# Ordering the GpSimd engine's setup fills ahead of its bf16 casts in the windowed-attention stage (heads1)

A Trainium2 kernel in raw Bass, reviewed for correctness before it was run.

## The reference

~~~python
import jax, jax.numpy as jnp
from jax import lax
import numpy as np
D_MODEL = 1024
BATCH = 1
SEQ = 1024
DEPTH = 2
GRID_W = 64
CTX_LEN = 256
N_MOD = 6
EPS = 1e-6
ROPE_BASE = 10000.0
QBLK = 128
NEG_INF = -1e30
A_HEADS = 12
A_NOPE = 64
A_ROPE = 32
A_QK = A_NOPE + A_ROPE
A_V = 64
A_Q_LORA = 256
A_KV_LORA = 128
A_IN = A_Q_LORA + A_KV_LORA + A_ROPE
B_GROUPS = 4
B_GDIM = 64
B_WIDTH = B_GROUPS * B_GDIM
EVEN_IN = A_IN + B_WIDTH
EVEN_MIX = A_HEADS * A_V + B_WIDTH
C_HEADS = 12
C_KV_HEADS = 4
C_GROUP = C_HEADS // C_KV_HEADS
C_HDIM = 64
C_WINDOW = 128
C_QW = C_HEADS * C_HDIM
C_KW = C_KV_HEADS * C_HDIM
D_GROUPS = 4
D_GDIM = 64
D_WIDTH = D_GROUPS * D_GDIM
D_WINDOWS = (2, 4, 8, 16)
ODD_IN = C_QW + 2 * C_KW + D_WIDTH
ODD_MIX = C_QW + D_WIDTH
D_FF = 2816
CONV_W = 3
N_EVEN = (DEPTH + 1) // 2
N_ODD = DEPTH // 2
kernel_name = 'hybrid_mla_fnet_swa_pool_dit'
def rmsnorm(x, g):
    xf = x.astype(jnp.float32)
    y = xf * lax.rsqrt(jnp.mean(xf * xf, axis=-1, keepdims=True) + EPS)
    return (y * g.astype(jnp.float32)).astype(x.dtype)
def modulate(u, shift, scale):
    return u * (1 + scale) + shift
def axial_rope_tables(rows, rot_dim, dtype):
    n_freq = rot_dim // 4
    inv = ROPE_BASE ** (-jnp.arange(n_freq, dtype=jnp.float32) / n_freq)
    row = jnp.broadcast_to(jnp.arange(rows, dtype=jnp.float32)[:, None], (rows, GRID_W)).reshape(-1)
    col = jnp.broadcast_to(jnp.arange(GRID_W, dtype=jnp.float32)[None, :], (rows, GRID_W)).reshape(-1)
    ang = jnp.concatenate([row[:, None] * inv, col[:, None] * inv], axis=-1)
    return jnp.cos(ang).astype(dtype), jnp.sin(ang).astype(dtype)
def apply_rope(x, cos, sin):
    h = x.shape[-1] // 2
    x1, x2 = x[..., :h], x[..., h:]
    cs, sn = cos[None, :, None, :], sin[None, :, None, :]
    return jnp.concatenate([x1 * cs - x2 * sn, x1 * sn + x2 * cs], axis=-1)
def attend_grouped(q, k, v, scale, sink=None):
    s = jnp.einsum('bqkgd,bskd->bkgqs', q, k).astype(jnp.float32) * scale
    if sink is not None:
        sk = jnp.broadcast_to(sink.astype(jnp.float32)[None, :, :, None, None], s.shape[:-1] + (1,))
        s = jnp.concatenate([s, sk], axis=-1)
    p = jax.nn.softmax(s, axis=-1)[..., :k.shape[1]].astype(v.dtype)
    return jnp.einsum('bkgqs,bskd->bqkgd', p, v)
def latent_dense_attention(q, k, v, k_ctx, v_ctx, scale):
    B, L, H, dq = q.shape
    nb = L // QBLK
    n_ctx = k_ctx.shape[1]
    qb = jnp.moveaxis(q.reshape(B, nb, QBLK, H, dq), 1, 0)
    def block(qi):
        s = jnp.concatenate([jnp.einsum('bqhd,bchd->bhqc', qi, k_ctx),
                             jnp.einsum('bqhd,bkhd->bhqk', qi, k)], axis=-1).astype(jnp.float32) * scale
        p = jax.nn.softmax(s, axis=-1).astype(v.dtype)
        return (jnp.einsum('bhqc,bchd->bqhd', p[..., :n_ctx], v_ctx)
                + jnp.einsum('bhqk,bkhd->bqhd', p[..., n_ctx:], v))
    o = lax.map(block, qb)
    return jnp.moveaxis(o, 0, 1).reshape(B, L, -1)
def window_attention(q, k, v, k_ctx, v_ctx, sink, scale):
    B, L = q.shape[:2]
    nb = L // QBLK
    n_ctx = k_ctx.shape[1]
    span = 3 * QBLK
    pad = ((0, 0), (QBLK, QBLK), (0, 0), (0, 0))
    k_pad, v_pad = jnp.pad(k, pad), jnp.pad(v, pad)
    qb = jnp.moveaxis(q.reshape((B, nb, QBLK) + q.shape[2:]), 1, 0)
    rel = jnp.arange(span)[None, :] - QBLK - jnp.arange(QBLK)[:, None]
    band = jnp.abs(rel) <= C_WINDOW
    sink_col = jnp.broadcast_to(sink.astype(jnp.float32)[None, :, :, None, None], (B, C_KV_HEADS, C_GROUP, QBLK, 1))
    def block(args):
        i, qi = args
        start = i * QBLK
        ki = lax.dynamic_slice_in_dim(k_pad, start, span, axis=1)
        vi = lax.dynamic_slice_in_dim(v_pad, start, span, axis=1)
        key_pos = start - QBLK + jnp.arange(span)
        valid = band & ((key_pos >= 0) & (key_pos < L))[None, :]
        s_ctx = jnp.einsum('bqkgd,bckd->bkgqc', qi, k_ctx).astype(jnp.float32) * scale
        s_win = jnp.einsum('bqkgd,bskd->bkgqs', qi, ki).astype(jnp.float32) * scale
        s_win = jnp.where(valid, s_win, NEG_INF)
        p = jax.nn.softmax(jnp.concatenate([s_ctx, s_win, sink_col], axis=-1), axis=-1).astype(v.dtype)
        return (jnp.einsum('bkgqc,bckd->bqkgd', p[..., :n_ctx], v_ctx)
                + jnp.einsum('bkgqs,bskd->bqkgd', p[..., n_ctx:n_ctx + span], vi))
    o = lax.map(block, (jnp.arange(nb), qb))
    return jnp.moveaxis(o, 0, 1).reshape(B, L, C_QW)
def fourier_mix(u, w_f):
    B, L, _ = u.shape
    z = u.reshape(B, L, B_GROUPS, B_GDIM).astype(jnp.float32)
    z = jnp.fft.fft2(z, axes=(1, 3), norm='ortho').real.astype(u.dtype)
    return jnp.einsum('blgc,gcd->blgd', z, w_f).reshape(B, L, B_WIDTH)
def multiscale_pool(u, w_p, p_scale):
    B, L, _ = u.shape
    z = u.reshape(B, L, D_GROUPS, D_GDIM).astype(jnp.float32)
    cs = jnp.concatenate([jnp.zeros((B, 1, D_GROUPS, D_GDIM), jnp.float32), jnp.cumsum(z, axis=1)], axis=1)
    t = jnp.arange(L)[:, None]
    half = jnp.asarray(D_WINDOWS, jnp.int32)[None, :] // 2
    lo = jnp.clip(t - half, 0, L)
    hi = jnp.clip(t + half, 0, L)
    grp = jnp.arange(D_GROUPS)[None, :]
    win_sum = cs[:, hi, grp, :] - cs[:, lo, grp, :]
    mean = win_sum / (hi - lo).astype(jnp.float32)[None, :, :, None]
    pooled = (mean - z).astype(u.dtype)
    y = jnp.einsum('blgc,gcd->blgd', pooled, w_p).reshape(B, L, D_WIDTH)
    return y * p_scale
def mla_keys_values(h, ckv_g, w_ukv, k_g):
    B, L, _ = h.shape
    ckv = h[..., A_Q_LORA:A_Q_LORA + A_KV_LORA]
    k_rope = h[..., A_Q_LORA + A_KV_LORA:A_IN]
    kv = (rmsnorm(ckv, ckv_g) @ w_ukv).reshape(B, L, A_HEADS, A_NOPE + A_V)
    k = jnp.concatenate([kv[..., :A_NOPE], jnp.broadcast_to(k_rope[:, :, None, :], (B, L, A_HEADS, A_ROPE))], axis=-1)
    return rmsnorm(k, k_g), kv[..., A_NOPE:]
def mla_queries(h, cq_g, w_uq, q_g):
    B, L, _ = h.shape
    q = (rmsnorm(h[..., :A_Q_LORA], cq_g) @ w_uq).reshape(B, L, A_HEADS, A_QK)
    return rmsnorm(q, q_g)
def rope_tail(x, cos, sin):
    return jnp.concatenate([x[..., :A_NOPE], apply_rope(x[..., A_NOPE:], cos, sin)], axis=-1)
def even_mixer(u_ctx, u_lat, w_in, cq_g, ckv_g, w_uq, w_ukv, q_g, k_g, w_f, w_out, cos, sin, ctx_out):
    scale = A_QK ** -0.5
    B, L, _ = u_lat.shape
    h_ctx = u_ctx @ w_in
    h_lat = u_lat @ w_in
    k_ctx, v_ctx = mla_keys_values(h_ctx, ckv_g, w_ukv, k_g)
    k_lat, v_lat = mla_keys_values(h_lat, ckv_g, w_ukv, k_g)
    q_lat = rope_tail(mla_queries(h_lat, cq_g, w_uq, q_g), cos, sin)
    k_lat = rope_tail(k_lat, cos, sin)
    o_lat = latent_dense_attention(q_lat, k_lat, v_lat, k_ctx, v_ctx, scale)
    y_lat = jnp.concatenate([o_lat, fourier_mix(h_lat[..., A_IN:], w_f)], axis=-1) @ w_out
    y_ctx = None
    if ctx_out:
        Bc, C, _ = u_ctx.shape
        q_ctx = mla_queries(h_ctx, cq_g, w_uq, q_g)[:, :, :, None, :]
        o_ctx = attend_grouped(q_ctx, k_ctx, v_ctx, scale).reshape(Bc, C, -1)
        y_ctx = jnp.concatenate([o_ctx, fourier_mix(h_ctx[..., A_IN:], w_f)], axis=-1) @ w_out
    return y_ctx, y_lat
def gqa_keys_values(h, k_g):
    B, L, _ = h.shape
    k = rmsnorm(h[..., C_QW:C_QW + C_KW].reshape(B, L, C_KV_HEADS, C_HDIM), k_g)
    v = h[..., C_QW + C_KW:C_QW + 2 * C_KW].reshape(B, L, C_KV_HEADS, C_HDIM)
    return k, v
def gqa_queries(h, q_g):
    B, L, _ = h.shape
    return rmsnorm(h[..., :C_QW].reshape(B, L, C_HEADS, C_HDIM), q_g)
def odd_mixer(u_ctx, u_lat, w_in, q_g, k_g, sink, w_p, p_scale, w_out, cos, sin, ctx_out):
    scale = C_HDIM ** -0.5
    B, L, _ = u_lat.shape
    h_ctx = u_ctx @ w_in
    h_lat = u_lat @ w_in
    k_ctx, v_ctx = gqa_keys_values(h_ctx, k_g)
    k_lat, v_lat = gqa_keys_values(h_lat, k_g)
    q_lat = apply_rope(gqa_queries(h_lat, q_g), cos, sin).reshape(B, L, C_KV_HEADS, C_GROUP, C_HDIM)
    k_lat = apply_rope(k_lat, cos, sin)
    o_lat = window_attention(q_lat, k_lat, v_lat, k_ctx, v_ctx, sink, scale)
    y_lat = jnp.concatenate([o_lat, multiscale_pool(h_lat[..., C_QW + 2 * C_KW:], w_p, p_scale)], axis=-1) @ w_out
    y_ctx = None
    if ctx_out:
        Bc, C, _ = u_ctx.shape
        q_ctx = gqa_queries(h_ctx, q_g).reshape(Bc, C, C_KV_HEADS, C_GROUP, C_HDIM)
        o_ctx = attend_grouped(q_ctx, k_ctx, v_ctx, scale, sink).reshape(Bc, C, C_QW)
        y_ctx = jnp.concatenate([o_ctx, multiscale_pool(h_ctx[..., C_QW + 2 * C_KW:], w_p, p_scale)], axis=-1) @ w_out
    return y_ctx, y_lat
def conv_ffn(u, w_up, conv_w, conv_b, w_down):
    h = u @ w_up
    hp = jnp.pad(h, ((0, 0), (1, 1), (0, 0)))
    h = hp[:, :-2] * conv_w[0] + hp[:, 1:-1] * conv_w[1] + hp[:, 2:] * conv_w[2] + conv_b
    return (jax.nn.silu(h[..., :D_FF]) * h[..., D_FF:]) @ w_down
def setup_inputs(seed: int = 0) -> dict:
    key = jax.random.key(seed)
    ks = iter(jax.random.split(key, 32))
    D = D_MODEL
    def nrm(shape, scale):
        return jax.random.normal(next(ks), shape, jnp.float32) * scale
    def gain(shape):
        return 1.0 + nrm(shape, 0.02)
    return {
        'x': nrm((BATCH, SEQ, D), 1.0),
        'c': nrm((BATCH, D), 1.0),
        'ctx': nrm((BATCH, CTX_LEN, D), 1.0),
        'c_ctx': nrm((D,), 1.0),
        'mod_w': nrm((DEPTH, D, N_MOD * D), 0.5 * D ** -0.5),
        'mod_b': nrm((DEPTH, N_MOD * D), 0.01),
        'norm1_g': gain((DEPTH, D)),
        'norm2_g': gain((DEPTH, D)),
        'mla_w_in': nrm((N_EVEN, D, EVEN_IN), D ** -0.5),
        'mla_cq_g': gain((N_EVEN, A_Q_LORA)),
        'mla_ckv_g': gain((N_EVEN, A_KV_LORA)),
        'mla_w_uq': nrm((N_EVEN, A_Q_LORA, A_HEADS * A_QK), A_Q_LORA ** -0.5),
        'mla_w_ukv': nrm((N_EVEN, A_KV_LORA, A_HEADS * (A_NOPE + A_V)), A_KV_LORA ** -0.5),
        'mla_q_g': gain((N_EVEN, A_QK)),
        'mla_k_g': gain((N_EVEN, A_QK)),
        'fnet_w': nrm((N_EVEN, B_GROUPS, B_GDIM, B_GDIM), B_GDIM ** -0.5),
        'even_w_out': nrm((N_EVEN, EVEN_MIX, D), EVEN_MIX ** -0.5),
        'win_w_in': nrm((N_ODD, D, ODD_IN), D ** -0.5),
        'win_q_g': gain((N_ODD, C_HDIM)),
        'win_k_g': gain((N_ODD, C_HDIM)),
        'win_sink': nrm((N_ODD, C_KV_HEADS, C_GROUP), 0.5),
        'pool_w': nrm((N_ODD, D_GROUPS, D_GDIM, D_GDIM), D_GDIM ** -0.5),
        'pool_scale': 0.5 + nrm((N_ODD, D_WIDTH), 0.1),
        'odd_w_out': nrm((N_ODD, ODD_MIX, D), ODD_MIX ** -0.5),
        'ffn_up': nrm((DEPTH, D, 2 * D_FF), D ** -0.5),
        'ffn_conv_w': nrm((DEPTH, CONV_W, 2 * D_FF), CONV_W ** -0.5),
        'ffn_conv_b': nrm((DEPTH, 2 * D_FF), 0.01),
        'ffn_down': nrm((DEPTH, D_FF, D), D_FF ** -0.5),
    }
def reference(x, c, ctx, c_ctx, mod_w, mod_b, norm1_g, norm2_g,
              mla_w_in, mla_cq_g, mla_ckv_g, mla_w_uq, mla_w_ukv, mla_q_g, mla_k_g, fnet_w, even_w_out,
              win_w_in, win_q_g, win_k_g, win_sink, pool_w, pool_scale, odd_w_out,
              ffn_up, ffn_conv_w, ffn_conv_b, ffn_down):
    rows = x.shape[1] // GRID_W
    cos_a, sin_a = axial_rope_tables(rows, A_ROPE, x.dtype)
    cos_w, sin_w = axial_rope_tables(rows, C_HDIM, x.dtype)
    h_ctx = ctx
    for i in range(DEPTH):
        ctx_out = i < DEPTH - 1
        j = i // 2
        m_lat = jnp.split((jax.nn.silu(c) @ mod_w[i] + mod_b[i])[:, None, :], N_MOD, axis=-1)
        m_ctx = jnp.split(jax.nn.silu(c_ctx) @ mod_w[i] + mod_b[i], N_MOD, axis=-1)
        u_lat = modulate(rmsnorm(x, norm1_g[i]), m_lat[0], m_lat[1])
        u_ctx = modulate(rmsnorm(h_ctx, norm1_g[i]), m_ctx[0], m_ctx[1])
        if i % 2 == 0:
            y_ctx, y_lat = even_mixer(u_ctx, u_lat, mla_w_in[j], mla_cq_g[j], mla_ckv_g[j], mla_w_uq[j], mla_w_ukv[j],
                                      mla_q_g[j], mla_k_g[j], fnet_w[j], even_w_out[j], cos_a, sin_a, ctx_out)
        else:
            y_ctx, y_lat = odd_mixer(u_ctx, u_lat, win_w_in[j], win_q_g[j], win_k_g[j], win_sink[j],
                                     pool_w[j], pool_scale[j], odd_w_out[j], cos_w, sin_w, ctx_out)
        x = x + m_lat[2] * y_lat
        x = x + m_lat[5] * conv_ffn(modulate(rmsnorm(x, norm2_g[i]), m_lat[3], m_lat[4]),
                                    ffn_up[i], ffn_conv_w[i], ffn_conv_b[i], ffn_down[i])
        if ctx_out:
            h_ctx = h_ctx + m_ctx[2] * y_ctx
            h_ctx = h_ctx + m_ctx[5] * conv_ffn(modulate(rmsnorm(h_ctx, norm2_g[i]), m_ctx[3], m_ctx[4]),
                                                ffn_up[i], ffn_conv_w[i], ffn_conv_b[i], ffn_down[i])
    return x
_drawn_inputs = setup_inputs
def setup_inputs(seed=0):
    import zlib
    import numpy as np
    out = dict(_drawn_inputs(seed))
    spreads = {}
    factors = {'ctx': 3.727,
     'mod_b': 4.363,
     'norm1_g': 8.0,
     'norm2_g': 6.51,
     'mla_cq_g': 8.0,
     'mla_ckv_g': 8.0,
     'mla_q_g': 8.0,
     'mla_k_g': 8.0,
     'win_q_g': 8.0,
     'win_k_g': 8.0,
     'win_sink': 8.0,
     'pool_scale': 4.642,
     'ffn_conv_b': 8.0}
    for name, (base, spread) in spreads.items():
        noise = np.random.default_rng([zlib.crc32(name.encode()), seed]).standard_normal(out[name].shape)
        drawn = base * np.exp(spread * noise) if base else spread * noise
        out[name] = __import__('jax').numpy.asarray(drawn.astype(out[name].dtype))
    for name, factor in factors.items():
        out[name] = (out[name] * factor).astype(out[name].dtype)
    return out
~~~

## The kernel before

This version failed with a data race:

~~~text
RaceCondition: Serialization hazard (Pool instruction with Q7 core 0 writing SBUF partitions 64-79 then Pool instruction with Q7 core 4 writing SBUF partitions 64-79): the earlier instruction is Pool instruction #222 and engine Pool is only synchronized with Pool instructions through #217 when the current instruction issues; two Q7 cores both reading, or both writing, the same 16 SBUF partitions at the same time can corrupt data and hang the Pool engine (seen on trn2 hardware). Make the Pool engine wait for the earlier instruction's completion before it issues the current one.
Earlier instruction:
I-8359 :  PL Memset out=[dt.float32@h1_ql3_8030_set+65536:[[1024, 64], [1, 1024]]] mode=Const constant=0  update:S[h1_one]++1
Current instruction:
I-8361 :  PL TensorCopy wait:S[h1_hi]>=1 out=[dt.bfloat16@X_set+17408:[[20480, 128], [1, 512]]] in=[dt.float32@h1_stage_h_8049_set:[[512, 128], [1, 512]]]  update:S[h1_cast]++1
~~~

Parts that the change does not touch are left out, as marked.

~~~python
from contextlib import ExitStack, contextmanager
from itertools import count
import numpy as np
import concourse.bass as bass
from concourse import mybir
F32 = mybir.dt.float32
BF16 = mybir.dt.bfloat16
F32R = mybir.dt.float32r
ALU = mybir.AluOpType
ACT = mybir.ActivationFunctionType
AX_X = mybir.AxisListType.X
ds = bass.ds
P = 128
D = 1024
KT = D // P
SEQ, CTX = 1024, 256
T = SEQ + CTX
GRID_W = 64
DEPTH = 2
N_MOD = 6
EPS = 1e-6
BANK = 512
CH = [(0, 512), (512, 1024), (1024, 1280)]
STREAMS = [(0, SEQ, 0), (SEQ, T, 1)]
A_HEADS, A_NOPE, A_ROPE, A_V = 12, 64, 32, 64
A_QK = A_NOPE + A_ROPE
A_SCALE = A_QK ** -0.5
C_HEADS, C_KV, C_HD = 12, 4, 64
C_GROUP = C_HEADS // C_KV
C_SCALE = C_HD ** -0.5
D_FF = 2816
FT = D_FF // P
MASKED = -1e30
C_IDENT, C_ONES, C_BONES, C_R0, C_R1, C_SEL, C_GE, C_LE, C_COSC, C_SINC = [i * P for i in range(10)]
N_CONST = 10 * P
(W_MODB, W_NG, W_CQG, W_CKVG, W_G0, W_G1, W_SINK, W_PS, W_FN, W_PW) = np.cumsum(
    [0, 192, 4 * KT * 2, 2, 1, 2, 2, 12, 2, 256]).tolist()
N_SMALL = W_PW + 256
# ... lines 39 to 90 left out
def program(nc, a, out):
    ctx = ExitStack()
    with ctx:
        def sb(name, shape, dt=F32):
            return ctx.enter_context(nc.sbuf_tensor(name, shape, dt))
        held = []
        def sem(name):
            held.append(nc.alloc_semaphore(name))
# ... lines 99 to 103 left out
        X = sb("X", [P, KT, T])
# ... lines 105 to 113 left out
        PS = ctx.enter_context(nc.psum_tensor("PS", [P, 8 * BANK], F32))
        BASE = -(-nc.sbuf_base // 32) * 32
        ARENA = (nc.sbuf_usable_end - BASE) // 4
        parts = count()
        O_ACC = ARENA - T
        O_SQ = ARENA - 4 * T
# ... lines 120 to 133 left out
        def input_and_mods(norm, rhs, take):
            GROUPS, GW = DEPTH * N_MOD * D // (4 * BANK), 4 * BANK
            TILES = 6
            LATER = (GROUPS - 1) * KT
# ... lines 138 to 140 left out
            W = [big(at + b * D, KT, P) for b in range(2)]
# ... lines 142 to 144 left out
            R = W0[:2] + [big(O_H + 6 * T - GW, GW), big(at, GW), big(at + GW, GW), big(at + 2 * GW, GW)]
# ... lines 146 to 150 left out
            MB, CB = [6, 3, 6, 6, 6, 6], 7
            slot = [i % 5 if i < 15 else 2 + (i - 15) % 4 for i in range(LATER)]
            turns = {(0, KT): 0, (1, 0): 1, (1, 4): 2, (2, 3): 3, (3, 4): 4, (4, 5): 5}
            AHEAD = {17: 2, 22: 3, 29: 4, 36: 5}
# ... lines 155 to 325 left out
        def split_norm(tag, layer, which, n, uh, ul, lnb, tt1, end=ARENA):
            chunks = [c for c in CH if c[0] < n]
            streams = [x for x in STREAMS if x[0] < n]
            s = {n_: nc.alloc_semaphore(tag + n_) for n_ in ("sq", "sum", "acc", "ln", "rinv", "t", "uh", "ul")}
# ... lines 330 to 386 left out
        def linear(tag, w, rhs, tiles, tokens, woff, take, source=None, norm=None, after=None, reload=False):
# ... lines 388 to 395 left out
            W = [big(woff + b * D, KT, P) for b in range(2)]
# ... lines 397 to 505 left out
        O_LNB, O_TT = ARENA - 3 * T, ARENA - 2 * T
# ... lines 507 to 509 left out
        def ffn(layer, n, norm, after=None, stored=None):
# ... lines 511 to 513 left out
            NG = FT // 2
            with ExitStack() as c2:
# ... lines 516 to 524 left out
                W = [buf(KT, P) for b in range(2)]
                Wh = [buf(KT, P, name=f"Wh{b}") for b in range(2)]
                Wl = [buf(KT, P, name=f"Wl{b}") for b in range(2)]
                WD = buf(2, D)
# ... lines 529 to 537 left out
                PLACES = [(0, 0), (0, 1), (1, 0), (1, 1)]
                UPB = [0, 3]
                DNB = [6, 7]
                by_tile = [(m, c) for m in range(KT) for c in range(len(chunks))]
                by_width = [o_ for o_ in by_tile if o_[1] < 2] + [o_ for o_ in by_tile if o_[1] == 2]
                NO = len(by_tile)
# ... lines 544 to 739 left out
        O_MIX = KT * T
        O_H = O_MIX + KT * T
        O_A = O_H + 6 * T
        u0 = place("u0h", 0, KT, T), place("u0l", O_MIX, KT, T)
        FIRST_END = O_A + 2 * T + 6 * D + 3 * 4 * BANK
        norm00 = split_norm("n0_", 0, 0, T, *u0, big(O_A, T), big(O_A + T, T), FIRST_END)
        U = big(0, KT, T)
        MIX = big(O_MIX, KT, T)
        H = big(O_H, 6, T)
# ... lines 749 to 754 left out
        def latents_and_fourier():
            HALF = SEQ // 2
# ... lines 757 to 765 left out
            E = take(2, HALF)
            O = take(2, HALF)
            FW = take(2, 2 * P)
            AB = take(6, 2, 2, P)
            AMID = take(2 * P)
            o = O_MIX
            SBS = take(2, HALF)
            DF = take(4, 2 * HALF + 2)
            ALT = take(HALF)
            DC = take(2, 2, CTX)
            assert o <= O_MIX + 6 * T
            COS, SIN, NYQ = slice(0, HALF), slice(HALF, 2 * HALF), slice(2 * HALF, 2 * HALF + 1)
# ... lines 778 to 930 left out
        def heads0():
# ... lines 932 to 958 left out
            NU = 11
            NA = NU - 1
            NM = 26
            LAST = A_HEADS - 1
            NS = 21
            OB, RB, TB = 3, 4, 6
            NB = [5, 7]
            PB = [RB, TB, RB, TB, RB, RB]
            CO, CS = TB * BANK + CTX, TB * BANK + CTX + P
            with ExitStack() as c2:
                s = {n: sem("h0_" + n) for n in
                     ("tab", "w0", "w1", "one", "zero", "kr", "krc", "krt", "krm", "krp", "krs", "S", "P", "PV", "raw", "rawc",
                      "sq", "nt", "ln", "rinv", "t1", "ts", "ta", "out", "cast", "vs", "mx", "mc", "mn", "mrow",
                      "mr", "o", "bc", "lnr", "rs", "fin", "ad")}
# ... lines 973 to 999 left out
                def _(pool):
                    pool.memset(sk[0:64, :], 0.0).then_inc(s["zero"], 1)
                    pool.wait_ge(s["zero"], 1)
                    for b in range(2):
                        pool.memset(ka[b][96:97, :], 1.0).then_inc(s["one"], 1)
                    pool.wait_ge(s["one"], 2)
                    def values(p):
                        at_least(pool, "PV", NU * (p - 1))
# ... lines 1008 to 1039 left out
                def _(pe):
# ... lines 1041 to 1140 left out
                    def head(h, b, use, prep, before):
                        for u in range(NU):
# ... lines 1143 to 1148 left out
                            for v in (2 * u, 2 * u + 1):
                                if v % 2:
                                    pv(h, b, u)
                                for one in steps_at(v) if prep else []:
                                    step(*one, h + 1, 1 - b, use)
                    pe.wait_ge(s["tab"], 16)
                    pe.wait_ge(s["one"], 2)
                    for c, (lo, hi) in enumerate(CH):
                        pe.wait_ge(s["kr"], 1)
# ... lines 1158 to 1163 left out
                    for u in range(NU):
                        for one in steps_of(u):
                            step(*one, 0, 0, 0)
                    qk(0, 0, 0)
                    head(0, 0, 0, True, False)
# ... lines 1169 to 1175 left out
                def _(act):
# ... lines 1177 to 1231 left out
                    def head(h, b, prep, before):
                        for u in range(NU):
# ... lines 1234 to 1239 left out
                            if prep:
                                for one in steps_of(u):
                                    step(*one, h + 1, 1 - b)
                        act.wait_ge(s["PV"], NU * h + NU)
                        at_least(act, "fin", h)
# ... lines 1245 to 1252 left out
                    for u in range(NU):
                        for one in steps_of(u):
                            step(*one, 0, 0)
                    exps(0, 0, 0)
                    head(0, 0, True, False)
# ... lines 1258 to 1263 left out
                def _(dve):
# ... lines 1265 to 1273 left out
                    def unit(p, b, w):
# ... lines 1275 to 1296 left out
                        T_ = ps(TB, n, slice(0, 96))
# ... lines 1298 to 1324 left out
                    T_ = PS[64:96, RB * BANK:RB * BANK + T]
# ... lines 1326 to 1330 left out
                    def steps(p, b):
                        for u in range(NU):
                            for one in steps_of(u):
                                step(*one, p, b)
                    steps(0, 0)
                    steps(1, 1)
# ... lines 1337 to 1353 left out
        O_Z = O_V1 + 10 * C_KV * 64
        PAD = 8
        ZW = SEQ + 2 * PAD
        O_B = O_Z + 2 * ZW
# ... lines 1358 to 1364 left out
        Z = big(O_Z, 2, ZW)
# ... lines 1366 to 1400 left out
                    pe.wait_ge(s["d"], 4 + 5 + 7)
                    for t_ in range(2):
                        for c in range(2):
                            mm = pe.matmul(ps(4 + 2 * t_ + c, BANK), sml[:, W_PW + t_ * P:W_PW + (t_ + 1) * P],
                                           Z[:, t_, PAD + c * BANK:PAD + (c + 1) * BANK], start=True, stop=True)
                        mm.then_inc(s["mm"], 1)
                @block.vector
                def _(dve):
                    dve.wait_ge(s["wh"], 1)
                    dve.tensor_tensor(wvl[:, :, :], wv, wvh[:, :, :].bitcast(F32), ALU.subtract).then_inc(s["wl"], 1)
                    n = 0
                    def chained(op):
                        nonlocal n
                        n += 1
                        op.then_inc(s["d"], 1)
                        dve.wait_ge(s["d"], n)
                    for t_ in range(2):
                        for e in (0, PAD + SEQ):
                            chained(dve.memset(Z[:, t_, e:e + PAD], 0.0))
                    dve.wait_ge(s["inv"], 16)
                    for t_ in range(2):
                        z = Z[:, t_, :]
                        chained(dve.tensor_tensor(Wd[0][:, 1:ZW], z[:, 0:ZW - 1], z[:, 1:ZW], ALU.add))
                        chained(dve.tensor_tensor(Wd[1][:, 2:ZW - 1], Wd[0][:, 1:ZW - 2], Wd[0][:, 3:ZW], ALU.add))
                        if t_ == 1:
                            chained(dve.tensor_tensor(Wd[0][:, 4:ZW - 3], Wd[1][:, 2:ZW - 5], Wd[1][:, 6:ZW - 1],
                                                      ALU.add))
                            chained(dve.tensor_tensor(Wd[1][:, PAD:PAD + SEQ], Wd[0][:, PAD - 4:PAD + SEQ - 4],
                                                      Wd[0][:, PAD + 4:PAD + SEQ + 4], ALU.add))
                        mean = Wd[0][:, PAD:PAD + SEQ]
                        for r, src in ((0, Wd[0]), (64, Wd[1])):
                            chained(dve.tensor_tensor(
                                mean[r:r + 64, :].rearrange("p (q n) -> p q n", n=CTX),
                                src[r:r + 64, PAD:PAD + SEQ].rearrange("p (q n) -> p q n", n=CTX),
                                inv[r:r + 64, 4 * t_:4 * t_ + 4, :], ALU.mult))
                        chained(dve.tensor_tensor(z[:, PAD:PAD + SEQ], mean, z[:, PAD:PAD + SEQ], ALU.subtract))
                    for t_ in range(2):
                        dve.wait_ge(s["mm"], t_ + 1)
                        dve.tensor_scalar(MIX1[:, 6 + t_, :], PS[:, (4 + 2 * t_) * BANK:(6 + 2 * t_) * BANK],
                                          sml[:, W_PS + t_:W_PS + t_ + 1], None, ALU.mult).then_inc(s["out"], 1)
        def heads1():
            free = [[KT * SEQ, O_QK1], [O_Z, ARENA]]
            def take(*shape):
                n = int(np.prod(shape))
                part = next(f for f in free if f[1] - f[0] >= n)
                part[0] += n
                return part[0] - n
            def halves(kind, n, size):
                return [place(f"h1_{kind}{b}", take(size), size) for b in range(n)]
            def plain(*shape):
                return big(take(*shape), *shape)
            QS = 4
            qh, ql = halves("qh", QS, SEQ), halves("ql", QS, SEQ)
            pr = [plain(2, BANK) for _ in range(3)]
            rope = [plain(SEQ), MIX1[:, 5, :]]
            ks, kh = halves("ks", 2, T), halves("kh", 2, T)
            acc = [plain(SEQ) for _ in range(2)]
            qb = [plain(SEQ // 2).bitcast(BF16) for _ in range(C_GROUP)]
            kb = [plain(T // 2).bitcast(BF16) for _ in range(2)]
            mc = plain(C_GROUP * 8)
            mcb = plain(C_GROUP * 4).bitcast(BF16)
            s8 = plain(C_HEADS)
            sq = QK1[:, 1:4:2, SEQ:T]
            stage_h = place("h1_stage_h", take(2, CTX), 2, CTX)
            stage_l = place("h1_stage_l", O_QK1, KT, T)[:, 5:8:2, SEQ:T]
            t1, lnb, osb = [X[:, 2 * b:2 * b + 2, SEQ:T] for b in range(3)]
            stage_b = X[:, 6, SEQ:T].bitcast(BF16)
            OB, RB, NB, TB = 3, 4, 6, 7
            FREE = {1: (0, 1), 2: (2, 3)}
            WIN = [(max(t - 1, 0), min(t + 2, 8)) for t in range(8)]
            pairs = [[(8, 0, 4), (8, 4, 8)], [(9, 0, 4), (9, 4, 8)]]
            pairs += [[(t, *WIN[t]), (7 - t, *WIN[7 - t])] for t in range(4)]
            NU = len(pairs)
            NA = 9
            JS = [2, 0, 1]
            prods = [(0, 0), (0, 1), (0, 2), (1, 0), (1, 1)]
            NW = len(prods)
            NP_ = NU * C_GROUP
            UPFRONT = -1
            slots = {}
            def at(pair, side, kind, *what):
                slots.setdefault((max(pair, UPFRONT), side if pair >= 0 else 0), []).append((kind, *what))
            def product(pair, G, w):
                at(pair - 1, 1 if pair > 1 else 0, "sq", G, w)
                at(pair - 1, 1 if pair > 1 else 0, "tn", G, w)
                at(pair, 0, "nt", G, w)
                at(pair, 1, "ro", G, w)
                at(pair + 1, 0, "hi", G, w)
                at(pair + 1, 1, "lo", G, w)
                at(pair + 1, 1, "ca", G, w)
            def upfront(n):
                for kind, w in [("sq", 0), ("nt", 0)] + [(kind, w + d) for w in range(n) for kind, d in (
                        ("tn", 0), ("ro", 0), ("sq", 1), ("nt", 1), ("hi", 0), ("lo", 0), ("ca", 0)) if w + d < n]:
                    at(UPFRONT, 0, kind, 0, w)
            def maxima(G, jj, places, row):
                for t_, (pair, side) in enumerate(places):
                    at(pair, side, "max", G, jj, t_)
                at(row, 0, "mn", G, jj)
                at(row, 1, "row", G, jj)
            EARLY = [(0, 0), (0, 1), (1, 0), (1, 1), (2, 0), (2, 1), (3, 0), (4, 0)]
            STEADY = [(0, 0), (0, 1), (1, 0), (2, 0), (2, 1), (3, 0), (3, 1), (4, 0)]
            def plan(G):
                o = NP_ * G
                if G == 0:
                    upfront(NW - 1)
                    product(1, G, NW - 1)
                else:
                    for w, r in enumerate((-15, -13, -12, -6, -3)):
                        product(o + r, G, w)
                for jj, r in enumerate((-8, -2, 4)):
                    if G == 0 and jj < 2:
                        maxima(G, jj, EARLY if jj else [(UPFRONT, 0)] * 8, 4 if jj else UPFRONT)
                    else:
                        maxima(G, jj, [(o + r + d, side) for d, side in STEADY], o + r + 5)
            for G in range(C_KV):
                plan(G)
            def steps(pair, side):
                return slots.get((pair, side), [])
            with ExitStack() as c2:
                s = {n: sem("h1_" + n) for n in
                     ("tab", "one", "zero", "pad", "s8", "S", "P", "PV", "sq", "nt", "ln", "rinv",
                      "t1", "ts", "ta", "out", "hi", "lo", "moved", "cast", "rounded", "mx", "mc", "mn", "mrow", "mr", "o", "es",
                      "ad", "bc", "lnr", "rs", "fin")}
                block = c2.enter_context(nc.Block())
                def at_least(eng, name, value):
                    if value > 0:
                        eng.wait_ge(s[name], value)
                def head(n):
                    return n // C_GROUP, JS[n % C_GROUP]
                def banks(G, w):
                    return FREE.get(NW * G + w, (NB, TB))
                def max_bank(G, jj, qt):
                    return 2 if (G, jj) == (0, 0) and qt % 2 else RB
                def queries(G, j):
                    return (C_GROUP * G + JS.index(j)) % QS
                def moves(G, w):
                    t_, c = prods[w]
                    b, lo, hi = G % 2, *CH[c]
                    top, bottom = slice(0, 64), slice(64, P)
                    first, second = [], []
                    def query(j, rows_):
                        n = queries(G, j)
                        first.extend((qh[n][half, lo:hi], rows_) for half in (top, bottom))
                        second.append((ql[n][top, lo:hi], rows_))
                    if t_ == 0:
                        first.extend(((ks[b][bottom, lo:hi], bottom), (kh[b][top, lo:hi], bottom)))
                        second.append((ks[b][top, lo:hi], bottom))
                        if c < 2:
                            query(2, top)
                    else:
                        query(0, top)
                        query(1, bottom)
                    return first, second
                def rounding(G, w):
                    t_, c = prods[w]
                    lo, hi = CH[c]
                    dsts = [(kb[G % 2], 64)] + [(qb[2], 0)] * (c < 2) if t_ == 0 else [(qb[0], 0), (qb[1], 64)]
                    return [(x[0:64, lo:hi], stage_b[r:r + 64, 0:hi - lo]) for x, r in dsts]
                def rounded(q):
                    return 16 * sum(len(rounding(*divmod(n, NW))) for n in range(q))
                def moved(q):
                    return 16 * sum(len(part) for n in range(q) for part in moves(*divmod(n, NW)))
                def halved(x, m):
                    return x[:, 0:m // CTX, :]
                def in_halves(x):
                    return x.rearrange("p (a b) -> p a b", b=CTX)
                @block.sync
                def _(sp):
                    for t_ in range(2):
                        sp.dma_start(rope[t_], a["rope1"][:, t_, 0:SEQ]).then_inc(s["tab"], 16)
                    sp.wait_ge(s["one"], 2 + QS)
                    for G in range(C_KV):
                        for w in range(NW):
                            q = NW * G + w
                            m = CH[prods[w][1]][1] - CH[prods[w][1]][0]
                            at_least(sp, "S", 2 * NU * (C_GROUP * G + (-3 if w < 3 else -1)))
                            first, second = moves(G, w)
                            sp.wait_ge(s["hi"], q + 1)
                            for dst, rows_ in first:
                                sp.dma_start(in_halves(dst).bitcast(F32), halved(stage_h[rows_], m).bitcast(F32))\
                                    .then_inc(s["moved"], 16)
                            sp.wait_ge(s["cast"], q + 1)
                            sp.wait_ge(s["pad"], 2 + C_GROUP)
                            at_least(sp, "mx", 24 * (G - 1) + (8 if w < 3 else 24))
                            for dst, x in rounding(G, w):
                                sp.dma_start(dst, x).then_inc(s["rounded"], 16)
                            sp.wait_ge(s["lo"], q + 1)
                            for dst, rows_ in second:
                                sp.dma_start(in_halves(dst).bitcast(F32), halved(stage_l[rows_], m).bitcast(F32))\
                                    .then_inc(s["moved"], 16)
                            sp.wait_ge(s["rounded"], rounded(q + 1))
                            sp.wait_ge(s["moved"], moved(q + 1))
                @block.gpsimd
                def _(pool):
                    for b in range(2):
                        pool.memset(kh[b][64:P, :].bitcast(F32), 0.0).then_inc(s["zero"], 1)
                        pool.wait_ge(s["zero"], b + 1)
                        pool.memset(kh[b][64:65, :].bitcast(F32), 1.0).then_inc(s["one"], 1)
                    for x in ql:
                        pool.memset(x[64:P, :].bitcast(F32), 0.0).then_inc(s["one"], 1)
                    def cast(G, w):
                        m = CH[prods[w][1]][1] - CH[prods[w][1]][0]
                        q = NW * G + w
                        pool.wait_ge(s["hi"], q + 1)
                        at_least(pool, "rounded", rounded(q))
                        pool.tensor_copy(in_halves(stage_b[:, 0:m]), halved(stage_h, m).bitcast(F32)).then_inc(s["cast"], 1)
                    def add(n, u):
                        ac, p = acc[n % 2], pr[u % 3]
                        pool.wait_ge(s["P"], 2 * NU * n + 2 * u + 2)
                        if u == 1:
                            at_least(pool, "bc", n - 1)
                            pool.tensor_tensor(ac.rearrange("p (a b) -> p a b", a=2), pr[0], p, ALU.add)\
                                .then_inc(s["ad"], 1)
                        for c in range(2 if u > 1 else 0):
                            _, q0, q1 = pairs[u][c]
                            pool.wait_ge(s["ad"], NA * n + 2 * u - 3 + c)
                            pool.tensor_tensor(ac[:, q0 * P:q1 * P], ac[:, q0 * P:q1 * P], p[:, c, 0:(q1 - q0) * P],
                                               ALU.add).then_inc(s["ad"], 1)
                    def casts(pair, side):
                        for kind, *what in steps(pair, side):
                            if kind == "ca":
                                cast(*what)
                    casts(UPFRONT, 0)
                    for n in range(C_HEADS):
                        for u in range(NU):
                            add(n, u)
                            casts(NU * n + u, 1)
                @block.tensor
                def _(pe):
                    done = {"nt": 0, "row": 0, "spread": 0, "max": 0}
                    def qk(n, u):
                        G, j = head(n)
                        for c, (kt, q0, q1) in enumerate(pairs[u]):
                            i = 2 * NU * n + 2 * u + c
                            w = (q1 - q0) * P
                            at_least(pe, "P", i - 2)
                            if u == 0 and c == 0:
                                pe.wait_ge(s["mr"], n + 1)
                                pe.wait_ge(s["moved"], moved(NW * G + (3 if j == 2 else NW)))
                            ends = [(kt - 1 >= q0 and kt < 8, 0, 0), (kt + 1 < q1 and kt < 8, w - P, 1)]
                            last = [e for e in ends if e[0]]
                            q = queries(G, j)
                            pe.matmul(ps(i % 3, w), ks[G % 2][:, kt * P:(kt + 1) * P], qh[q][:, q0 * P:q1 * P],
                                      start=True, stop=False)
                            mm = pe.matmul(ps(i % 3, w), kh[G % 2][:, kt * P:(kt + 1) * P], ql[q][:, q0 * P:q1 * P],
                                           start=False, stop=not last)
                            for e in last:
                                mm = pe.matmul(ps(i % 3, w)[:, e[1]:e[1] + P], identb[:, :], maskb[:, e[2], :],
                                               start=False, stop=(e is last[-1]))
                            mm.then_inc(s["S"], 1)
                    def value(n, u, unit, c, lo, hi, stop):
                        G, _ = head(n)
                        kt, q0, _ = pairs[u][unit]
                        return pe.matmul(ps(OB, BANK, slice(64 * c, 64 * c + 64))[:, (lo - 4 * c) * P:(hi - 4 * c) * P],
                                         V1[:, kt, G, :], pr[u % 3][:, unit, (lo - q0) * P:(hi - q0) * P],
                                         start=(kt == 8), stop=stop)
                    def pv(n, u):
                        pe.wait_ge(s["P"], 2 * NU * n + 2 * u + 2)
                        if u == 0:
                            at_least(pe, "o", n)
                        (_, a0, a1), (_, b0, b1) = pairs[u]
                        value(n, u, 0, 0, a0, min(a1, 4), False)
                        mm = value(n, u, 1, 1, max(b0, 4), b1, False)
                        if a1 > 4:
                            value(n, u, 1, 0, b0, 4, True)
                            mm = value(n, u, 0, 1, 4, a1, True)
                        mm.then_inc(s["PV"], 1)
                    def spread(n):
                        at_least(pe, "out", done["nt"])
                        pe.wait_ge(s["ad"], NA * (n + 1))
                        for c in range(2):
                            pe.matmul(ps(NB, BANK, slice(64 * c, 64 * c + 64)), ones[:, 0:64],
                                      acc[n % 2][:, c * BANK:(c + 1) * BANK], start=True, stop=False)
                        pe.wait_ge(s["es"], n + 1)
                        for c in range(2):
                            mm = pe.matmul(ps(NB, BANK, slice(64 * c, 64 * c + 64)), ones[96:97, 0:64],
                                           ql[n % QS][96:97, c * BANK:(c + 1) * BANK].bitcast(F32), start=False, stop=True)
                        mm.then_inc(s["bc"], 1)
                        done["spread"] += 1
                    def norms(G, w):
                        t_, c = prods[w]
                        lo, hi = CH[c]
                        q = NW * G + w
                        pe.wait_ge(s["sq"], q + 1)
                        at_least(pe, "lo", q if q > 3 else max(q - 2, 0))
                        at_least(pe, "fin", done["spread"])
                        nb, tb = banks(G, w)
                        m = hi - lo
                        mm = pe.matmul(in_halves(ps(nb, m)), bones, halved(sq, m), start=True, stop=True)
                        if c < 2:
                            mm = pe.matmul(ps(tb, m), rot1[:, 1 - t_, :], QK1[:, 2 * G + t_, lo:hi],
                                           start=True, stop=True)
                        mm.then_inc(s["nt"], 1)
                        done["nt"] += 1
                    def maximum(G, jj, qt):
                        pe.wait_ge(s["rounded"], rounded(NW * G + (3 if jj == 0 else 4 if qt < 4 else 5)))
                        if (G, jj, qt) == (0, 0, 0):
                            pe.wait_ge(s["lo"], 3)
                        done["max"] += 1
                        at_least(pe, "mc", done["max"] - (2 if (G, jj) == (0, 0) else 1))
                        at_least(pe, "mr", done["row"])
                        rb = max_bank(G, jj, qt)
                        q = qb[JS[jj]][:, qt * P:(qt + 1) * P]
                        k = kb[G % 2]
                        lo, hi = WIN[qt]
                        nk = (hi - lo) * P
                        pe.matmul(ps(rb, BANK)[:, CTX:BANK], q, k[:, SEQ:T], start=True, stop=True)
                        pe.matmul(ps(rb + 1, nk), q, k[:, lo * P:hi * P], start=True, stop=False)
                        if qt > 0:
                            mm = pe.matmul(ps(rb + 1, P), identb[:, :], maskb[:, 0, :], start=False, stop=(qt == 7))
                        if qt < 7:
                            mm = pe.matmul(ps(rb + 1, nk)[:, nk - P:nk], identb[:, :], maskb[:, 1, :],
                                           start=False, stop=True)
                        mm.then_inc(s["mx"], 1)
                    def rows(G, jj):
                        R = C_GROUP * G + jj
                        pe.wait_ge(s["mn"], R + 1)
                        at_least(pe, "mc", done["max"])
                        at_least(pe, "mr", R)
                        for m in range(8):
                            mm = pe.matmul(ps(RB + m // 4, BANK, slice(64, 65))[:, (m % 4) * P:(m % 4 + 1) * P],
                                           mcb[:, 8 * jj + m:8 * jj + m + 1], identb[:, :], start=True, stop=True)
                        mm.then_inc(s["mrow"], 1)
                        done["row"] += 1
                    def side(pair, which):
                        for kind, *what in steps(pair, which):
                            if kind == "nt":
                                norms(*what)
                            elif kind == "max":
                                maximum(*what)
                            elif kind == "row":
                                rows(*what)
                    pe.wait_ge(s["pad"], 2 + C_GROUP)
                    side(UPFRONT, 0)
                    pe.wait_ge(s["one"], 2 + QS)
                    qk(0, 0)
                    for n in range(C_HEADS):
                        for u in range(NU):
                            if u + 1 < NU:
                                qk(n, u + 1)
                            elif n + 1 < C_HEADS:
                                qk(n + 1, 0)
                            if u == 1 and n:
                                spread(n - 1)
                            side(NU * n + u, 0)
                            pv(n, u)
                            side(NU * n + u, 1)
                    pe.wait_ge(s["fin"], C_HEADS - 1)
                    spread(C_HEADS - 1)
                @block.scalar
                def _(act):
                    done = {"rinv": 0, "rs": 0}
                    def square(G, w):
                        t_, c = prods[w]
                        lo, hi = CH[c]
                        q = NW * G + w
                        at_least(act, "nt", q)
                        act.activation(halved(sq, hi - lo), in_halves(QK1[:, 2 * G + t_, lo:hi]), ACT.Square)\
                            .then_inc(s["sq"], 1)
                    def inverse(G, w):
                        lo, hi = CH[prods[w][1]]
                        m = hi - lo
                        q = NW * G + w
                        act.wait_ge(s["nt"], q + 1)
                        at_least(act, "rinv", q)
                        at_least(act, "rs", done["rs"])
                        done["rinv"] += 1
                        nb, _ = banks(G, w)
                        act.activation(halved(lnb, m), in_halves(ps(nb, m)), ACT.Ln, bias=eps[:, 0:1],
                                       scale=1.0 / C_HD).then_inc(s["ln"], 1)
                        act.wait_ge(s["ln"], q + 1)
                        act.activation(in_halves(ps(nb, m)), halved(lnb, m), ACT.Exp, scale=-0.5)\
                            .then_inc(s["rinv"], 1)
                    def high(G, w):
                        m = CH[prods[w][1]][1] - CH[prods[w][1]][0]
                        q = NW * G + w
                        act.wait_ge(s["out"], q + 1)
                        at_least(act, "moved", moved(q))
                        at_least(act, "cast", q)
                        act.activation(halved(stage_h, m), in_halves(ps(banks(G, w)[1], m)), ACT.Copy)\
                            .then_inc(s["hi"], 1)
                    def row(G, jj):
                        act.wait_ge(s["mrow"], C_GROUP * G + jj + 1)
                        act.activation(ql[(C_GROUP * G + jj) % QS][64:65, :], PS[64:65, RB * BANK:RB * BANK + SEQ],
                                       ACT.Copy).then_inc(s["mr"], 1)
                    def side(pair, which):
                        for kind, *what in steps(pair, which):
                            if kind == "sq":
                                square(*what)
                            elif kind == "nt":
                                inverse(*what)
                            elif kind == "hi":
                                high(*what)
                            elif kind == "row":
                                row(*what)
                    def attend(n, u):
                        pair = NU * n + u
                        at_least(act, "PV", pair - 2)
                        m, v = divmod(pair - 3, NU)
                        if pair >= 3:
                            at_least(act, "ad", NA * m + (1 if v < 2 else 2 * v - 1))
# ... lines 1802 to 1816 left out
                    def end(n):
# ... lines 1818 to 1822 left out
                        at_least(act, "bc", n)
                        act.activation(ql[n % QS][96:97, :], ql[n % QS][64:65, :].bitcast(F32), ACT.Exp, scale=C_SCALE,
                                       bias=sml[64:65, W_SINK + h:W_SINK + h + 1]).then_inc(s["es"], 1)
                    side(UPFRONT, 0)
# ... lines 1827 to 1840 left out
                def _(dve):
# ... lines 1842 to 1862 left out
                    def rotated(G, w):
# ... lines 1864 to 1878 left out
                        T_ = ps(tb, m)
# ... lines 1880 to 1949 left out
def kernel(**inputs):
# ... lines 1951 to 1979 left out
    put(W_SINK, np.tile(f["win_sink"].reshape(1, -1), (P, 1)))
# ... lines 1981 to 2010 left out
    for name, v in z.items():
        v = np.ascontiguousarray(v)
        arrays["in_" + name] = v
        args[name] = nc.dram_tensor("in_" + name, v.shape, F32, kind="ExternalInput").ap()
    out = nc.dram_tensor("out", (P, KT, SEQ), F32, kind="ExternalOutput").ap()
# ... lines 2016 to 2020 left out
~~~

## The change

In `heads1` the GpSimd engine first fills the padding rows of the key and query operands, then rounds each staged product to bf16 and accumulates softmax denominators. The fills cover only partitions 64–127, while the casts cover all 128, so different Q7 cores touch the same partitions in the two phases. The change makes the GpSimd engine wait for all six counted fills on semaphore `one` before its first cast. Values and schedule are otherwise meant to stay as they were.

~~~diff
--- before.py
+++ after.py
@@ -1597,8 +1597,9 @@
                         pool.wait_ge(s["zero"], b + 1)
                         pool.memset(kh[b][64:65, :].bitcast(F32), 1.0).then_inc(s["one"], 1)
                     for x in ql:
                         pool.memset(x[64:P, :].bitcast(F32), 0.0).then_inc(s["one"], 1)
+                    pool.wait_ge(s["one"], 2 + QS)
                     def cast(G, w):
                         m = CH[prods[w][1]][1] - CH[prods[w][1]][0]
                         q = NW * G + w
                         pool.wait_ge(s["hi"], q + 1)
~~~

## The check

The check is the build for the chip, then a run in the instruction-level simulator with its race detector on. The run must end, and the outputs must be finite and agree with the reference within bounds. The ways it can end:

A. it passes
B. a data race: two accesses to the same memory (SBUF, PSUM or DRAM) that nothing orders, a PSUM bank conflict among them
C. a semaphore race: a wait that different increments can meet, or an increment or clear that is not ordered with a wait and can change what the wait sees
D. deadlock or hang: instructions wait on each other for ever, whether the build finds the cycle, the simulator stops, or the run times out
E. NaN or inf turns up in an output or on the way
F. wrong values: finite, but they differ from the reference by more than the check allows
G. a read of memory that was never written or still holds another tile's data, or an access out of bounds
H. the build refuses the kernel: no space, an operand or instruction that the hardware rules do not allow, or a check of the builder such as low-precision accumulation
I. the chip stops the program with an error

## The review, before the run

**The reported hazard.** The block's Pool instructions are zero/one for `kh[0]`, zero/one for `kh[1]`, then four `ql` fills. The tool names the `ql3` fill as #222 and says Pool is synchronised through #217. Counting back, #217 is the second `zero` fill, which matches `pool.wait_ge(s["zero"], b + 1)`.

A fill of `x[64:P, :]` puts core 0 on partitions 64–79, while the 128-partition cast puts core 4 there. The Trainium skill ("GPSIMD Engine Reference") states that consecutive Pool instructions do not order the cores and that a completion semaphore does.

**Count on `one`.** There are two increments from `kh[b][64:65, :]` and four from `for x in ql`, with QS = 4. That gives 6 = `2 + QS`. All come from Pool instructions ahead of the wait, so it can be met. It covers #216 and #218–#222, and #215 and #217 were already covered by `zero`. SP and PE wait for the same total.

**Other Pool pairs in the block.** The fills all start at partition 64, so core 0 keeps 64–79 among them. The run also got past them. Every later Pool instruction, `cast` and `add`, covers 128 partitions with one core mapping. No second mapping change remains.

**`stage_h`.** ACT writes it and Pool, SP and DVE read it.
- Pool waits `hi >= q+1`.
- ACT's next write waits `moved(q)` and `cast >= q`.
- `moved(q)` includes the second DMAs, which follow `lo >= q`, so the DVE read is covered too.

**`stage_b`.** Pool writes it after `rounded(q)`, and SP reads it after `cast >= q+1`. It is `X[:, 6, SEQ:T]`, while `t1`, `lnb` and `osb` end at tile 5.

**Shared DMA semaphores.** SP waits for the full `rounded(q+1)` and `moved(q+1)` each trip. Every consumer waits on trip totals, so no partial sum can pass a wait.

**`kb`/`qb` reuse.** For G=1, w<3 the wait is `mx >= 8`, which frees `qb[2]`. For w≥3 it is 24, which frees `qb[0]` and `qb[1]`. For G=2, 32 covers all 24 old readers of `kb[0]`.

**`ks`/`qh` reuse.** For G=1, w≥3, `S >= 24` means heads 0 and 1 are finished, so slots 0 and 1 are free. For G=2, `S >= 36` frees buffer 0.

**`acc` and `pr`.** `add` issues 1 + 2·4 = 9 increments per head and waits `NA*n + 2u - 3 + c`, so each add follows its predecessor. `spread` waits 9(n+1), and the last needs 108 = 9·12. `attend` waits for the add and the PV that used its `pr` slot three pairs earlier.

**PSUM.** The upfront maxima alternate banks 4,5 and 2,3, with `mc` allowing two in flight. `lo >= 3` frees banks 2,3 first. `qk(0,0)` waits `mr >= 1` before banks 0–2 are reused, and OB (bank 3) is written only later.

**Deadlock, the tightest place.** PE at pair 2, side 0 runs `maximum(0,1,4)` and needs `rounded(5)`.
- That needs ACT `hi` for w=4 at (2,0) and Pool's cast at (2,1), after `add(0,2)`, which needs `P >= 6`.
- The scores for pair 2 were issued at u=1, so ACT can produce them while PE stalls.
- SP issues the rounding DMAs before it waits for `lo`, so DVE sitting on the `mx` wait does not close a cycle.
- Upfront, w=0..3 is cast before any Pool `add`, and none of those casts needs a probability.

**Numerics.** The bf16 scores only choose the softmax shift. The same `ql` row 64 feeds both the scores and the sink exponential, so its rounding cancels. The wait changes no value.

**Initialisation.** `pad >= 5` precedes the `kb`/`qb` DMAs and the first PE work. SP's wait on `one`, carried through `rounded`, PE, DVE and PE again, orders ACT's write of `ql` row 64 after the fill.

**Least trusted.** The rest of `heads1` ran beyond the point where the earlier run stopped, and the DVE section and ACT's loop are not shown. The tail after it is probably the same helpers that layer 0 already exercised.

Chances: A 0.79, B 0.08, C 0.02, D 0.03, E 0.01, F 0.04, G 0.01, H 0.01, I 0.01.

Forecast: A.

## The result

The version deadlocked.

~~~text
DeadlockException: Deadlock detected!
simulate(): machine quiescent with 10 timeline(s) still parked — deadlock:
  core 0 I-10649: parked on SemWait { wait: SyncWait { sync_type: semaphore, id: 125, ant_name: Some("h1_nt"), wait_mode: sem_ge_imm, wait_value: Some(8), wait_reg: None }, receive_overhead_ns: 4 }
  core 0 I-11465: parked on SemWait { wait: SyncWait { sync_type: semaphore, id: 145, ant_name: Some("h1_mx"), wait_mode: sem_ge_imm, wait_value: Some(21), wait_reg: None }, receive_overhead_ns: 7 }
  core 0 I-11467: parked on DeviceAcquire { device: Engine { engine: DVE, component: WAIT_STAGE }, role: OTHER, parts: DeviceParts { mask: 65535, mode: 0 } }
  core 0 I-8149: parked on SemWait { wait: SyncWait { sync_type: semaphore, id: 141, ant_name: Some("h1_lo"), wait_mode: sem_ge_imm, wait_value: Some(7), wait_reg: None }, receive_overhead_ns: 0 }
  core 0 I-8408: parked on SemWait { wait: SyncWait { sync_type: semaphore, id: 140, ant_name: Some("h1_hi"), wait_mode: sem_ge_imm, wait_value: Some(8), wait_reg: None }, receive_overhead_ns: 8 }
  core 0 I-8966: parked on DeviceAcquire { device: Engine { engine: PE, component: WAIT_STAGE }, role: OTHER, parts: DeviceParts { mask: 65535, mode: 0 } }
  core 0 I-8966: parked on SemWait { wait: SyncWait { sync_type: semaphore, id: 141, ant_name: Some("h1_lo"), wait_mode: sem_ge_imm, wait_value: Some(7), wait_reg: None }, receive_overhead_ns: 29 }
  core 0 I-8968: parked on DeviceAcquire { device: Engine { engine: PE, component: WAIT_STAGE }, role: OTHER, parts: DeviceParts { mask: 65535, mode: 0 } }
  Core 0: DVE waits for PE, PE waits for DVE.
  The program has branches, so an instruction said to be still to come may never run.
  Core 0: DVE is stuck at I-11465 (TensorReduce, kernel.py:1902): h1_mx (Sem145) is 20 and must be >= 21. PE I-8977 (Matmult, kernel.py:1713) would add 1, but comes 8 instructions after I-8966, where PE is stuck; 75 more instructions would add to it.
  Core 0: PE is stuck at I-8966 (Matmult, kernel.py:1690): h1_lo (Sem141) is 6 and must be >= 7. DVE I-11468 (TensorTensor, kernel.py:1893) would add 1, but comes 2 instructions after I-11465, where DVE is stuck; 13 more instructions would add to it.
  Core 0: ACT is stuck at I-10649 (EventSemaphore, just before kernel.py:1770): h1_nt (Sem125) is 7 and must be >= 8. PE I-8966 (Matmult, kernel.py:1690) would add 1, but PE is stuck at it; 12 more instructions would add to it.
[cut]
~~~

## The repair

A later version passed the same check. Against the failing version:

~~~diff
--- before.py
+++ after.py
@@ -1499,21 +1499,21 @@
                 at(row, 1, "row", G, jj)
             EARLY = [(0, 0), (0, 1), (1, 0), (1, 1), (2, 0), (2, 1), (3, 0), (4, 0)]
             STEADY = [(0, 0), (0, 1), (1, 0), (2, 0), (2, 1), (3, 0), (3, 1), (4, 0)]
             def plan(G):
                 o = NP_ * G
                 if G == 0:
                     upfront(NW - 1)
                     product(1, G, NW - 1)
                 else:
-                    for w, r in enumerate((-15, -13, -12, -6, -3)):
+                    for w, r in enumerate((-15, -13, -9, -6, -3)):
                         product(o + r, G, w)
-                for jj, r in enumerate((-8, -2, 4)):
+                for jj, r in enumerate((-7, -2, 4)):
                     if G == 0 and jj < 2:
                         maxima(G, jj, EARLY if jj else [(UPFRONT, 0)] * 8, 4 if jj else UPFRONT)
                     else:
                         maxima(G, jj, [(o + r + d, side) for d, side in STEADY], o + r + 5)
             for G in range(C_KV):
                 plan(G)
             def steps(pair, side):
                 return slots.get((pair, side), [])
             with ExitStack() as c2:
~~~

## Why

**Cause.** The fault is the slot table built by `plan`, not the added Pool wait. With `NU` = 6 and `C_GROUP` = 3, `NP_` = 18. The line `enumerate((-15, -13, -12, -6, -3))` puts group 1's products w=1 and w=2 on neighbouring pairs, 18-13 = 5 and 18-12 = 6.

`product` then gives these slots:
- w=1 (q = 5+1 = 6): `lo` at (pair+1, side 1) = (6,1).
- w=2 (q = 7): `nt` at (pair, side 0) = (6,0).

In `norms`, PE waits `at_least(pe, "lo", q if q > 3 else max(q - 2, 0))`. For q = 7 that is `lo` >= 7, and the seventh increment is the `lo` of q = 6. So PE waits in slot (6,0) for work planned in slot (6,1). That alone might be only a stall.

**The cycle.** Group 0's jj=2 maxima start at pair 4 and follow `STEADY`, after 16 earlier ones. Number 20 falls at (6,0) and number 21 at (6,1). `plan(0)` runs before `plan(1)` and `at` appends, so in (6,1) the maximum stands ahead of `lo`.

- PE, in code order at pair 6: maximum 20, `norms(1, 2)`, `pv`, maximum 21.
- DVE, in code order: the reduction of maximum 21, then the `lo` of q = 6. The tool places I-11468 two instructions after I-11465.

PE stands at the norm and needs DVE's `lo`. DVE stands at the earlier reduction and needs PE's maximum 21, which follows the norm.

**Match with the message.**
- `h1_mx` is 20 and needs 21. The total is 12·8 = 96, so 75 remain after the 21st.
- `h1_lo` is 6 and needs 7. The total is 20, so 13 remain after the seventh.
- I-8966 itself would add to `h1_nt`. That fits w=2, which is `(0, 2)`: `if c < 2` is false, so the norm has a single matmul and it carries the increment.
- ACT waiting on `nt` >= 8 (q = 7), Pool on `hi` >= 8 (q = 7) and SP on `lo` >= 7 (q = 6) are downstream of the pair.

The pattern would recur at pairs 24 and 42 for groups 2 and 3, by the same offsets; those were not reached.

The added `pool.wait_ge(s["one"], 2 + QS)` let the run go past the earlier race and is not among the waits shown. The schedule was the same in the previous version, which stopped before reaching this point.

**Repair.** Changing -12 to -9 moves w=2 to pair 9. Its `nt` is now at (9,0), well after the `lo` of w=1 at (6,1). From group 1 on, consecutive products are then at least two pairs apart; group 1's sit at 3, 5, 9, 12, 15. This `lo` edge from an earlier PE slot to a later DVE slot is gone for those groups, so this removes the cycle rather than silencing the check, and the repaired version passed.

Changing -8 to -7 does not touch the reported cycle. It appears to follow from the move. With w=2 at pair 9 its cast sits at (10,1), and the first jj=0 maximum waits for `rounded(NW*G + 3)`. At -8 that maximum would be at (10,0), one side ahead of the cast; at -7 it is at (11,0).

The evidence does not settle whether -9 with -8 would hang (not run). A similar order exists in group 0: `maximum(0,1,4)` at (2,0) waits for a cast at (2,1). The failing run got through that, since `mx` went past 13.

## On a chip

Yes: the two waits can never be met, so the kernel would hang until the execution timeout. This rests on the code's order and on the Trainium skill: "VectorE" and "ScalarE" queues are strict FIFO and PE pulls only LDWEIGHTS ahead while MATMULs keep program order ("TensorE: Matmul & The Clock Gate"), and "Debugging Trainium Hangs" lists unsatisfiable semaphore waits as a cause. No chip run is shown.

## The review in hindsight

The step that went wrong is "**Deadlock, the tightest place.** PE at pair 2, side 0 runs `maximum(0,1,4)`". That place was worked out correctly and the run did pass it. It was called the tightest, though, without expanding the slot table for the steady groups.

The printed offsets -13 and -12 are the only neighbours one apart. Setting `at(pair + 1, 1, "lo", G, w)` for w=1 beside `at(pair, 0, "nt", G, w)` for w=2 shows the `norms` wait on `lo` pointing at a later slot. `STEADY` with r = 4 then puts a maximum in that same slot (6,1), appended first because `plan(0)` runs first. That DVE walks the list in this order was not printed, but it was the case to suspect.

"Least trusted" did name the rest of `heads1` as lying beyond the earlier stop, and the fault was there. Its sentence about the tail concerns code after `heads1`, which this run did not reach.

The analysis of the Pool wait was right: the wait could be met and the reported race did not return.

## What to carry to other kernels

When a change removes an early stop, the code after it has not been run, so check it as if it were new. In a software-pipelined schedule driven by offsets, expand the slot table for a steady trip as well as for the first. For each wait, check that its producer's slot comes no later than the waiter's; where it comes later, look for anything ahead of the producer on its own engine that needs the waiter's engine, directly or through another engine. The order in which entries are appended to one slot is part of that check.
